# A change to a kernel

A Trainium2 kernel in Tile. Each change is traced through the code before it is run; then its result is given, and at the end why.

## The inputs

From the reference program:

~~~python
D_MODEL = 1024
BATCH = 1
SEQ = 2048
DEPTH = 2
GRID_W = 64
CTX_LEN = 256
EPS = 1e-6
NEG_INF = -1e30
f32 = jnp.float32
SSD_HEADS = 16
SSD_HEAD_DIM = 64
SSD_GROUPS = 2
SSD_STATE = 128
SSD_CONV = 5
SSD_CHUNK = 128
SSD_INNER = SSD_HEADS * SSD_HEAD_DIM
SSD_BC = SSD_GROUPS * SSD_STATE
SSD_XBC = SSD_INNER + 2 * SSD_BC
ATT_HEADS = 16
ATT_KV_HEADS = 4
ATT_HEAD_DIM = 64
WINDOW = 128
ATT_BLOCK = 128
ROPE_THETA = 10000.0
ATT_Q = ATT_HEADS * ATT_HEAD_DIM
ATT_KV = 2 * ATT_KV_HEADS * ATT_HEAD_DIM
EVEN_SPLITS = [SSD_INNER,
               SSD_INNER + SSD_XBC,
               SSD_INNER + SSD_XBC + 2 * SSD_HEADS,
               SSD_INNER + SSD_XBC + 2 * SSD_HEADS + ATT_Q,
               SSD_INNER + SSD_XBC + 2 * SSD_HEADS + ATT_Q + ATT_KV]
EVEN_IN = SSD_INNER + SSD_XBC + 2 * SSD_HEADS + ATT_Q + ATT_KV + ATT_Q
EVEN_OUT = SSD_INNER + ATT_Q
S5_WIDTH = 1024
S5_GROUP_CH = 16
S5_GROUPS = S5_WIDTH // S5_GROUP_CH
S5_STATE = 64
N_ODD = DEPTH // 2
~~~

The reference program's inputs, by name, type and shape:

~~~text
x: float32 [1, 2048, 1024]
c: float32 [1, 1024]
ctx: float32 [1, 256, 1024]
c_ctx: float32 [1024]
e_norm_w: float32 [1, 1024]
e_ada_w: float32 [1, 1024, 3072]
e_ada_b: float32 [1, 3072]
e_w_in: float32 [1, 1024, 5152]
e_conv_w: float32 [1, 5, 1536]
e_conv_b: float32 [1, 1536]
e_dt_bias: float32 [1, 2, 16]
e_a_log: float32 [1, 2, 16]
e_d_skip: float32 [1, 16]
e_ssd_norm_w: float32 [1, 1024]
e_sink: float32 [1, 16]
e_w_out: float32 [1, 2048, 1024]
o_norm_w: float32 [1, 1024]
o_ada_w: float32 [1, 1024, 3072]
o_ada_b: float32 [1, 3072]
o_w_in: float32 [1, 1024, 2048]
o_lam_re: float32 [1, 2, 64, 64]
o_lam_im: float32 [1, 2, 64, 64]
o_log_step: float32 [1, 2, 64]
o_b_re: float32 [1, 64, 64, 16]
o_b_im: float32 [1, 64, 64, 16]
o_c_re: float32 [1, 64, 16, 64]
o_c_im: float32 [1, 64, 16, 64]
o_d_skip: float32 [1, 1024]
o_glu_w: float32 [1, 1024, 1024]
o_glu_b: float32 [1, 1024]
o_w_out: float32 [1, 1024, 1024]
final_norm_w: float32 [1024]
~~~

## The kernel

This version passes the check below. Parts that the changes do not touch are left out, as marked.

~~~python
import numpy as np
from contextlib import ExitStack
import concourse.bass as bass
import concourse.tile as tile
from concourse import mybir
F32 = mybir.dt.float32
F32R = mybir.dt.float32r
BF = mybir.dt.bfloat16
I32 = mybir.dt.int32
AF = mybir.ActivationFunctionType
ALU = mybir.AluOpType
AX = mybir.AxisListType
# ... lines 13 to 51 left out
class Proj:
# ... lines 53 to 57 left out
    def plan(self, S):
        for blk in S:
            self.uses[blk.col] = self.uses.get(blk.col, 0) + 1
    def again(self, col, n, shape, tag, to):
        if (col, n) not in self.kept:
            return None
        pool, bufs, th, tl = to or (self.wp, self.wbufs, tag + "h", tag + "l")
# ... lines 65 to 92 left out
    def stream(self, S, prep, hook=None, ahead_w=1, hold=0):
        rows, todo, ahead = {}, [c for c in S[0].chunks if c not in self.X], None
        self.plan(S)
# ... lines 96 to 109 left out
        K, small = self.wb, S[0].M < P
        for blk in S[:K + small]:
            blk.begin()
        if not K:
            for blk in S[:ahead_w]:
                blk.begin()
        for ci, ch in enumerate(S[0].chunks if K else ()):
# ... lines 117 to 119 left out
            for n, blk in enumerate(S[:K]):
                if not small and ci + 1 == len(S[0].chunks) and n == 1:
                    S[K].begin()
# ... lines 123 to 125 left out
        for n, blk in enumerate(S[:K]):
# ... lines 127 to 129 left out
        for n, blk in enumerate(S):
            if n < K:
                continue
            for blk_ in S[n + 1:n + ahead_w + 1]:
# ... lines 134 to 136 left out
            m = next((m for m in range(n + 1, len(S)) if S[m].chunks != blk.chunks), None)
            if m is not None and m != ahead and n >= hold - 3 and (m <= n + 2 or len(blk.chunks) < 3):
                ahead = m
                todo += [c for c in S[m].chunks if c not in self.X]
                load()
            last = n + 1 < len(S) and S[n + 1].chunks != blk.chunks
            for ci, ch in enumerate(blk.chunks):
# ... lines 144 to 148 left out
                if last and ch not in S[n + 1].chunks:
# ... lines 150 to 152 left out
class Feat:
    cost = 2.6
    def __init__(self, pj, col, evac, end=None, M=P, chunks=(0, 1, 2), to=None, stage=None, eng=None):
        self.pj, self.col, self.evac, self.fin, self.M, self.chunks = pj, col, evac, end, M, chunks
        self.to, self.stage, self.eng, self.w = to, stage, eng, None
    def begin(self):
        pj = self.pj
        if not self.w:
            self.w = pj.again(self.col, 0, [P, 8, self.M], "w", self.to)
        if not self.w:
            self.w = pj.net.weight(pj.wp, dap(pj.w_d, self.col, [[pj.ld, P], [P * pj.ld, 8], [1, self.M]]), [P, 8, self.M], "w", pj.wbufs,
                                   to=self.to, stage=self.stage, sb=pj.sb, eng=self.eng)
    def chunk(self, ci, ch):
        (wh, wl), (xh, xl) = self.w, self.pj.X[ch]
        ps = self.pj.pp.tile([P, 256], F32, tag="mm", name="mm", bufs=2)
# ... lines 168 to 185 left out
            ps = self.pj.pp.tile([P, 256], F32, tag="mm", name="mm", bufs=2)
# ... lines 187 to 194 left out
class Net:
# ... lines 196 to 229 left out
    def weight(self, pool, src, shape, tag, bufs, dma=None, to=None, stage=None, sb=2, eng=None):
# ... lines 231 to 233 left out
        pool, bufs, th, tl = to or (pool, bufs, tag + "h", tag + "l")
        wh = pool.tile(shape, F32R, tag=th, name=tag + "h", bufs=bufs)
        nc.scalar.activation(wh, w, AF.Copy)
        wl = pool.tile(shape, F32R, tag=tl, name=tag + "l", bufs=bufs)
# ... lines 238 to 240 left out
        mm = self.nc.tensor.matmul
        mm(ps, lhsT=ah, rhs=bh, start=first, stop=False)
        mm(ps, lhsT=ah, rhs=bl, start=False, stop=False)
        mm(ps, lhsT=al, rhs=bh, start=False, stop=last)
# ... lines 245 to 301 left out
        th = c.tile([P, 8, 2], F32, name="cvt")
        nc.scalar.activation(th, cv, AF.Tanh, scale=0.5)
        nc.vector.memset(self.sv, 0.0)
        nc.vector.scalar_tensor_tensor(th, th, 1.0, cv, op0=ALU.add, op1=ALU.mult)
# ... lines 306 to 363 left out
    def xT_chunk(self, pool, pp, xt, mod, bufs, out, tp=2):
# ... lines 365 to 382 left out
    def even_in(self):
        nc, i, tc = self.nc, self.i, self.tc
        with ExitStack() as st:
# ... lines 386 to 389 left out
            self.vq = vq = e(self.pool("e1v", bufs=2))
            self.vp = vp = e(self.pool("e1t", bufs=2))
            self.sp = sp = e(self.pool("e1s", bufs=1))
# ... lines 393 to 396 left out
            T4 = lambda tag: sp.tile([P, D], F32, tag=tag, name=tag, bufs=2)
# ... lines 398 to 402 left out
            self.row_scale(xp, x0, rst[:, 0:6], junk=lambda: vq.tile([P, 896], F32, tag="cT", name="cT", bufs=2).bitcast(BF)[:, 0:D])
# ... lines 404 to 419 left out
            for p in (1, 0):
                br = vq.tile([P, 256], F32, tag="tz", name="adab")
# ... lines 422 to 425 left out
                        w = wp.tile([P, D], F32, tag=("wh", "wl")[n % 2], name="adaw", bufs=3)
# ... lines 427 to 446 left out
            def stats(th):
                self.row_scale(xp, [(lambda t=t: self.x_load(xp, xsrc(6 * th + t))) for t in range(6)], rst[:, 6 * th:6 * th + 6])
# ... lines 449 to 491 left out
            def silu_out(ps, out):
                tz = vq.tile([P, 256], F32, tag="tz", name="tz")
                nc.scalar.activation(tz, ps, AF.Tanh, scale=0.5)
                nc.vector.scalar_tensor_tensor(out, tz, 1.0, ps, op0=ALU.add, op1=ALU.mult)
            def conv_block(th, b):
# ... lines 497 to 504 left out
                    end = 130 + 768
                n = sum(s[1] for s in segs)
                ntl = n // P
                tl0 = (0, 5, 11)[th]
                def evac(ci, ps):
                    if ci == 0:
                        R = o["R"] = vp.tile([P, 904], F32, name="cR")
                        if th == 0:
                            nc.gpsimd.memset(R[:, 0:2], 0.0)
                            nc.gpsimd.memset(R[:, 258:262], 0.0)
                        else:
                            nc.sync.dma_start(R[:, 0:130], self.carry_d[th - 1, b])
                        if th == 2:
                            nc.gpsimd.memset(R[:, end:end + 2], 0.0)
                    nc.scalar.activation(o["R"][:, put(ci):put(ci) + 256], ps, AF.Copy)
                def conv():
                    R = o["R"]
                    if th < 2:
                        nc.sync.dma_start(self.carry_d[th, b], R[:, end - 130:end])
                    acc = vp.tile([P, 896], F32, name="cA", bufs=1)
                    for (s, m, q) in segs:
                        nc.scalar.activation(acc[:, q:q + m], R[:, s:s + m], AF.Identity, bias=cbv[:, b:b + 1], scale=cw[:, b:b + 1])
                    for j in range(1, 5):
                        for (s, m, q) in segs:
                            nc.vector.scalar_tensor_tensor(acc[:, q:q + m], R[:, s + j:s + j + m], cw[:, 12 * j + b:12 * j + b + 1],
                                                           acc[:, q:q + m], op0=ALU.mult, op1=ALU.add)
                    tg = vq.tile([P, 896], F32, tag="cT", name="cT", bufs=2)
                    nc.scalar.activation(tg[:, :n], acc[:, :n], AF.Tanh)
                    nc.vector.scalar_tensor_tensor(tg[:, :n], tg[:, :n], 1.0, acc[:, :n], op0=ALU.add, op1=ALU.mult)
                    if b >= 8:
                        dst = self.bt_d if b < 10 else self.ct_d
                        nc.sync.dma_start(dst[(b % 2) * P:(b % 2 + 1) * P, tl0 * P:tl0 * P + n], tg[:, :n])
                    def tok():
                        dst, c0, wd = (self.xs_d, b * P, D) if b < 8 else (self.btok_d, (b - 8) * P, 256)
                        for q0 in range(0, ntl, 4):
                            m = min(4, ntl - q0)
                            ps = pp.tile([P, 4, P], F32, tag="tp", name="tp", bufs=2)
                            for q in range(m):
                                nc.tensor.transpose(ps[:, q, :], tg[:, (q0 + q) * P:(q0 + q + 1) * P], self.ident)
                            ev = vp.tile([P, 4, P], F32, tag="cE", name="cE")
                            nc.scalar.activation(ev[:, :m, :], ps[:, :m, :], AF.Copy)
                            nc.sync.dma_start(dap(dst, (tl0 + q0) * P * wd + c0, [[wd, P], [P * wd, m], [1, P]]), ev[:, :m, :])
                        if b == 7:
                            self.done.add(("xbc", th))
                    if b < 10:
                        self.after(12.0, tok)
                return pj.feat(1024 + b * P, evac, conv, chunks=thr(th))
            def rest_blocks(th):
                t0 = th * TT
                def zblk(zb):
                    def ez(t, ps):
                        if t % 2 == 0:
                            self._zt = vp.tile([P, 2, 256], F32, tag="cE", name="zt")
                        silu_out(ps, self._zt[:, t % 2, :])
                        if t % 2:
                            nc.sync.dma_start(dap(self.z_d, (t0 + (t - 1) * P) * D + zb * 256, [[D, P], [P * D, 2], [1, 256]]), self._zt)
                    return pj.tok(zb * 256, ez, (lambda: self.done.add(("z", th))) if zb == 3 else None, chunks=thr(th))
                def wide(col, dst, silu):
                    o = {}
                    def evac(ci, ps):
                        if ci == 0:
                            o["e"] = vq.tile([P, 896], F32, tag="cT", name="qev")[:, 0:TT]
                        if silu:
                            silu_out(ps, o["e"][:, ci * 256:ci * 256 + 256])
                        else:
                            nc.scalar.activation(o["e"][:, ci * 256:ci * 256 + 256], ps, AF.Copy)
                    return pj.feat(col, evac, lambda: nc.sync.dma_start(dst[:, t0:t0 + TT], o["e"]), chunks=thr(th))
                def evv(t, ps):
                    if t % 2 == 0:
                        self._zt = vp.tile([P, 2, 256], F32, tag="cE", name="zt")
                    nc.scalar.activation(self._zt[:, t % 2, :], ps, AF.Copy)
                    if t % 2:
                        nc.sync.dma_start(dap(self.v_d, (t0 + (t - 1) * P) * 256, [[256, P], [P * 256, 2], [1, 256]]), self._zt)
                R = [zblk(zb) for zb in range(4)]
                R += [wide(2592 + b * P, self.q_d[b * P:(b + 1) * P] if b < 8 else self.k_d[(b - 8) * P:(b - 7) * P], False)
                      for b in range(10)]
                R += [pj.tok(2592 + 1024 + 256, evv, chunks=thr(th))]
                R += [wide(4128 + b * P, self.g_d[b * P:(b + 1) * P], True) for b in range(8)]
                return R
            def sequence():
# ... lines 585 to 593 stand in the diff
                    if ci == 0:
                        dT[0] = vq.tile([P, 896], F32, tag="cT", name="dT")[0:32, 0:TT]
                    nc.scalar.activation(dT[0][:, ci * 256:ci * 256 + 256], ps[0:32, :], AF.Copy)
# ... lines 597 to 604 stand in the diff
                Q = []
                for c in range(NT):
                    yield ("wait", ("xbc", 0 if c < 5 else 1 if c < 11 else 2))
                    st = {}
                    for q in range(4):
                        self.ssd_fa(c, q, st)
                        Q.append((c, q, st))
                        if len(Q) > QL:
                            self.ssd_fb(*Q.pop(0))
                        yield FW
                for x in Q:
                    self.ssd_fb(*x)
                    yield FW
                for c in (1, 0) + tuple(range(17, 1, -1)):
                    if c > 1:
                        yield ("wait", ("z", c // 6))
                    for _ in self.ssd_ba(c):
                        yield 1
                yield ("wait", ("z", 0))
                for c in (1, 0):
                    self.ssd_gt()
                    self.ssd_gate(c, None)
                    yield 2
                self.ssd_gt()
            self.gz = None
            self.add(stream2(), 74 * FW + 76, 3 * (13 * 7.8 + 3 * 5 * 5.2 + 18 * 7.8) - SSD_END, (("xbc", 2), SSD_SLOW))
            self.merge(stream1())
    clk = pe = 0.0
    def after(self, us, fn):
        self.due.append((self.clk + us, fn))
    def tick(self, us):
        self.clk += us
        while True:
            d = [x for x in self.due if x[0] <= self.clk]
            if not d:
                break
            x = min(d, key=lambda x: x[0])
            self.due.remove(x)
            x[1]()
    def flush(self):
        while self.due:
            self.tick(1.0)
    def add(self, g, n, span, slow=(None, 1.0)):
        x = [g, n, 0.0, None, span, slow]
        self.st.append(x)
        return x
    def turn(self, x):
        while x in self.st and x[2] > 0:
            if x[3] is not None:
                if self.pe < x[3][1] if x[3][0] == "until" else x[3] not in self.done:
                    x[2] = 0.0
                    return
                x[3] = None
            try:
                y = next(x[0])
            except StopIteration:
                self.st.remove(x)
                return
            if isinstance(y, tuple):
                x[3] = y if y[0] == "until" else y[1]
            else:
                self.pe += y
                x[2] -= y
                x[1] -= y
    def drain(self, x):
        while x in self.st:
            x[2] = 1.0
            self.turn(x)
    def merge(self, main):
        for y in main:
            self.tick(y)
            self.pe += y
            for x in list(self.st):
                if x is self.hold:
                    continue
                x[2] += y * (max(x[1], 0) / x[4] if x[4] > 0 else 9.0) * (x[5][1] if x[5][0] not in self.done else 1.0)
                x[4] -= y
                self.turn(x)
        self.flush()
        while self.st:
# ... lines 685 to 688 left out
    def dt_part(self, th, dT, dtb, ab, tri_x, ones):
        nc, vp, vq, pp = self.nc, self.vp, self.vq, self.pp
# ... lines 691 to 717 left out
            pf = pp.tile([P, 6, 32], F32, tag="mm", name="mm", bufs=2)
# ... lines 719 to 736 left out
        def rows_():
            rows = vq.tile([P, 7, P], F32, tag="cT", name="rows")[0:32, 0:6, :]
# ... lines 739 to 746 left out
    def ssd_load(self, c):
        nc, sp = self.nc, self.sp
        tk = slice(c * P, (c + 1) * P)
        xs = sp.tile([P, D], F32, name="xs", bufs=2)
        nc.sync.dma_start(xs, self.xs_d[tk, :])
        ct = sp.tile([P, 2, P], F32, name="ct", bufs=2)
        nc.sync.dma_start(ct, dap(self.ct_d, c * P, [[L, P], [P * L, 2], [1, P]]))
        bt = sp.tile([P, 256], F32, name="bt", bufs=2)
        nc.sync.dma_start(bt, self.btok_d[tk, :])
        return xs, ct, bt
    def ssd_xw(self, d, c, xs):
        nc, sp = self.nc, self.sp
        xw = sp.tile([P, D], F32, tag="xw", name="xw", bufs=2)
# ... lines 760 to 762 left out
    def ssd_decay(self, d, c):
        h = self.sp.tile([P, D], F32, tag="h", name="h", bufs=2)
# ... lines 765 to 787 left out
    def ssd_fa(self, c, qq, st):
        nc, sp, pp = self.nc, self.sp, self.pp
        V, G = nc.vector, nc.gpsimd
        if qq == 0:
            st["l"] = xs, ct, bt = self.ssd_load(c)
            bT = sp.tile([P, 2, P], F32, name="bT", bufs=2)
# ... lines 794 to 797 left out
            st["c"] = cU, cL = [sp.tile([P, 2, P], F32, name=n, bufs=1) for n in ("cU", "cL")]
            for t, m in ((cU, self.maskU), (cL, self.maskL)):
                V.tensor_tensor(t, pc, m[:, None, :].to_broadcast([P, 2, P]), ALU.mult)
            st["y"] = y = sp.tile([P, D], F32, name="y", bufs=2)
# ... lines 802 to 804 left out
        cU, cL = st["c"]
        g, h0 = qq // 2, qq * 4
        sh = [P, 4, P]
        rf = sp.tile(sh, F32, name="rf", bufs=2)
        rb = sp.tile(sh, F32, name="rb", bufs=2)
# ... lines 810 to 812 left out
        w1 = sp.tile(sh, F32, name="w1", bufs=1)
        w2 = sp.tile(sh, F32, name="w2", bufs=3)
        for h in range(4):
            hh = h0 + h
            A.activation(rf[:, h], rf[:, h], AF.Identity, bias=self.s_P[:, c, hh:hh + 1])
            A.activation(w1[:, h], cL[:, g], AF.Copy, scale=self.s_dt[:, c, 16 + hh:17 + hh])
        for h in range(4):
            hh = h0 + h
            V.scalar_tensor_tensor(rf[:, h], rb[:, h], self.s_P[:, c, 16 + hh:17 + hh], rf[:, h], op0=ALU.add, op1=ALU.min)
            V.scalar_tensor_tensor(w2[:, h], cU[:, g], self.s_dt[:, c, hh:hh + 1], w1[:, h], op0=ALU.mult, op1=ALU.add)
# ... lines 823 to 827 left out
    def ssd_fb(self, c, qq, st):
        nc, sp, pp = self.nc, self.sp, self.pp
# ... lines 830 to 833 left out
            st["py"] = pp.tile([P, 8, 64], F32, tag="yd", name="yd")
        py = st["py"]
# ... lines 836 to 838 left out
        if qq % 2:
            nc.vector.tensor_tensor(y[:, gs], y[:, gs], py.rearrange("p h q -> p (h q)"), ALU.add)
            if self.hst[0] is not None:
                t = sp.tile([P, 512], F32, tag="yt", name="yt", bufs=2)
# ... lines 843 to 850 left out
    def ssd_ba(self, c):
        nc, sp = self.nc, self.sp
        xs, ct, bt = self.ssd_load(c)
        tk = slice(c * P, (c + 1) * P)
        y = sp.tile([P, D], F32, name="y", bufs=2)
# ... lines 856 to 859 left out
        for g in range(2):
            gs = slice(g * 512, g * 512 + 512)
            if self.hst[1] is not None:
                t = sp.tile([P, 512], F32, tag="yt", name="yt", bufs=2)
# ... lines 864 to 875 left out
    def ssd_gate(self, c, y):
        nc, sp = self.nc, self.sp
        tk = slice(c * P, (c + 1) * P)
        if y is None:
            y = sp.tile([P, D], F32, name="y", bufs=2)
            nc.sync.dma_start(y, self.yp_d[tk, :])
        z = sp.tile([P, D], F32, tag="xw", name="z", bufs=2)
        nc.sync.dma_start(z, self.z_d[tk, :])
        nc.gpsimd.tensor_tensor(z, z, y, ALU.mult)
        ss = sp.tile([P, 1], F32, name="yss", bufs=2)
        nc.scalar.activation(y, z, AF.Square, accum_out=ss)
        nc.vector.tensor_scalar(ss, ss, 0.25 / D, EPS, op0=ALU.mult, op1=ALU.add)
        r = self.rsqrt(sp, ss, 1, "yr")
# ... lines 889 to 891 left out
    def ssd_gt(self):
# ... lines 893 to 896 left out
        for hb in range(2):
# ... lines 898 to 901 left out
            ev = self.sp.tile([P, 4, P], F32, tag="yt", name="yev", bufs=2)
            nc.vector.tensor_tensor(ev, ps, self.nwc[:, hb * 4:hb * 4 + 4, None].to_broadcast([P, 4, P]), ALU.mult)
            nc.sync.dma_start(dap(self.ysT_d, hb * 4 * P * L + c * P, [[L, P], [P * L, 4], [1, P]]), ev)
    def attention(self):
# ... lines 906 to 908 left out
        with ExitStack() as st:
# ... lines 910 to 987 left out
            def score(qt, hk, h4):
# ... lines 989 to 994 left out
                ps = pp.tile([P, 1024], F32, tag="S", name="S", bufs=2)
# ... lines 996 to 1028 left out
                th = wk.tile([P, 4, P], F32R, name="th", bufs=LAG + 1 + HOLD)
# ... lines 1030 to 1044 left out
            def finish(qt):
# ... lines 1046 to 1052 left out
                def rest():
# ... lines 1054 to 1058 left out
                    if qt == ORDER[-1]:
                        nc.sync.dma_start(rb[0:NH], i["k_sel"].rearrange("p (a b) -> p a b", a=8))
                        pb = pp.tile([P, 8, P], F32, tag="S", name="rp", bufs=2)
# ... lines 1062 to 1221 left out
    def out_proj(self, e):
# ... lines 1223 to 1251 left out
        for t in range(NT):
# ... lines 1253 to 1272 left out
            for k in range(8):
                if t == NT - 1 and k == 2:
                    self.W1 = [self.weight(wa, dap(i["o_w_in"], b * P, [[2048, P], [P * 2048, 8], [1, P]]), [P, 8, P], "w", 1,
                                           to=(wa, 1, f"wh{b}", f"wl{b}"), eng=V,
# ... lines 1277 to 1506 left out
    def odd_proj(self):
# ... lines 1508 to 1561 left out
        def feat(col, evac, end, ch):
# ... lines 1563 to 1565 left out
            to = (wa, 1, f"wh{n % 3}", f"wl{n % 3}") if n % 3 < 2 else None
            stage = lambda s: xp.tile(s, F32, tag="xin", name="w", bufs=4) if n == 2 else wa.tile(s, F32, tag="x3", name="x3")
            blk = pj.feat(col, evac, end, chunks=ch, to=to, stage=stage, eng=V if n < C0 + 1 else None)
# ... lines 1569 to 1589 left out
        def gblk(ch, b):
            o = {}
            def evac(ci, ps):
                if ci == 0:
                    o["e"] = vp.tile([P, TT], F32, name="uev")
                tz = vp.tile([P, 256], F32, name="tz")
                A.activation(tz, ps, AF.Tanh, scale=0.5)
                V.scalar_tensor_tensor(o["e"][:, ci * 256:ci * 256 + 256], tz, 1.0, ps, op0=ALU.add, op1=ALU.mult)
# ... lines 1598 to 1601 left out
        S = [ublk([0], b) for b in range(C0)] + [ublk([0, 1, 2], b) for b in range(C0, 8)] + [ublk([1, 2], b) for b in range(C0)]
        S += [ublk(ch, b) for ch in parts[1:3] for b in range(8)] + [gblk(ch, b) for ch in (parts[2], parts[1], parts[3]) for b in range(8)]
# ... lines 1604 to 1612 left out
        yield from pj.stream(S, prep, hook, 2, C0)
# ... lines 1614 to 1954 left out
~~~

## The check

Each version is built for the chip and then run in the instruction-level simulator with its race detector on. The run must end, and the outputs must be finite and agree with the reference within bounds. A version can fail by a data race, a semaphore race, a deadlock, NaN or inf, wrong values, a read of memory that it has not written, or a refusal by the build. The simulator fills memory that was never written with NaN and refuses most reads of bytes that still belong to an earlier tile. Tile gives a tile its slot at its first write; tiles of one tag take their slots in the order in which the code first writes them, while other ready work may be reordered; a deadlock over slots is found when the kernel is built.

## Change 1, to the kernel above

~~~diff
--- before.py
+++ after.py
@@ -585,9 +585,9 @@
                 S = []
                 for th in range(3):
                     S += [dtblk(th)] + [conv_block(th, b) for b in (8, 9, 10, 11, 0, 1, 2, 3, 4, 5, 6, 7)]
-                for th in (2, 1, 0):
-                    S += rest_blocks(th)
-                return S
+                    if th != 1:
+                        S += rest_blocks(th)
+                return S + rest_blocks(1)
             def dtblk(th):
                 dT = [None]
                 def evac(ci, ps):
@@ -597,8 +597,8 @@
                 return pj.feat(2560, evac, lambda: self.after(DTA, lambda: self.dt_part(th, dT[0], dtb, ab, tri_x, ones)), M=32, chunks=thr(th),
                                to=(vq, 2, "tz", "tz") if th else (sp, 1, "cU", "cL"))
             def hook(n):
-                if n in (1, 14):
-                    stats(n // 13 + 1)
+                if n in (14, 38):
+                    stats(1 if n == 14 else 2)
             def stream1():
                 yield from pj.stream(sequence(), prep, hook, AH)
             def stream2():
~~~

### Trace

1. Hunks.
   - `sequence()`: `rest_blocks(0)` (23 blocks) now follows the conv blocks of third 0. Third 1 has only dt and conv, then third 2 with its rest, and `rest_blocks(1)` comes last. This moves users of vq tags "tz" and "cT", vp tag "cE" and PSUM tag "mm".
   - `hook`: `stats(1)` moves from n=1 to n=14, and `stats(2)` from n=14 to n=38. This touches `rst`.

2. Block numbers. `rest_blocks` gives 4 z + 10 q/k + 1 v + 8 g = 23, and dt plus conv gives 13.
   - New order: th 0 at 0..12, rest(0) at 13..35, th 1 at 36..48, th 2 at 49..61, rest(2) at 62..84, rest(1) at 85..107.
   - Old order: dt blocks at 0, 13 and 26, rest from 39.
   - The dt block of third 1 is now S[36], and its predecessors S[28]..S[35] are the eight `wide(4128 + b * P, ..., True)` blocks. Before, its predecessors were conv blocks.

3. Are the statistics in time? The next third's load is allowed at `m <= n + 2`, so third 1 loads at n=34 and third 2 at n=47. `stats(1)` comes at 14 and `stats(2)` at 38, both earlier in code order. The reload for rest(1) at n=83 uses columns already written. This closes.

4. Does stream2 read z or xbc before they are emitted? The forward part yields `("wait", ("xbc", ...))`. The backward part waits on `("z", c // 6)`, needing z2, then z1, then z0. `z1` is now emitted last, at blocks 85..88, and `turn` simply returns while it is absent. The main stream does not depend on stream2 here, so this costs only delay.

5. Does the conv-to-z boundary hurt tag "cE"? Pending `tok` calls allocate `ev` beside an open `zt`. Blocks 12/13 have the same shape as the old 38/39 boundary: five token tiles now, seven then, giving two `ev` tiles either way. One `ev` is released by its own store, so the other `ev` can use that slot while `zt` stays open.

6. What does the dt block hold? `to=(vq, 2, "tz", "tz") if th else (sp, 1, "cU", "cL")`. For third 1, `weight` unpacks `pool, bufs, th, tl = to` and makes `wh` with `tag=th` and `wl` with `tag=tl`. Both land in vq tag "tz", which has 2 slots. The shape [P, 8, 32] is 256 fp32 values, so it fits the slot. `again` unpacks the same `to`, so a kept weight would be directed at the same tag.

7. When are they written? In `stream`, `for blk_ in S[n + 1:n + ahead_w + 1]:` stands before the block's chunk loop. Its body is left out. Its range, and the start `for blk in S[:ahead_w]: blk.begin()`, indicate that it begins the following blocks. With AH of at least 1, S[36] is begun no later than the top of n=35, before S[35]'s chunks. The two first writes take both "tz" slots after earlier silu tiles free them.

8. Who else uses "tz" then? S[35] is the last g block, and its `evac` calls `silu_out`, which makes `tz = vq.tile([P, 256], F32, tag="tz", name="tz")` for each of 3 chunks. In code order these first writes come after `wh` and `wl`, so chunk 0's `tz` must wait for one of them to be released. Conv blocks write their tanh into `tg` of tag "cT", so the old order had no "tz" request between begin and use.

9. Can `wh` or `wl` be released first? They are released after the matmuls of S[36]. Those write "mm" tiles, `bufs=2`, first written in code order. S[35] takes chunk 0 into slot 0 and chunk 1 into slot 1. Chunk 2 needs a slot whose evacuation has finished, but each evacuation is `nc.scalar.activation(tz, ps, ...)` followed by a vector op reading `ps`, and both need a "tz" tile. So chunk 2 cannot begin, and S[36]'s matmuls stand behind it.

10. The cycle is: tz of S[35] chunk 0 → release of wh/wl → matmuls of S[36] → an "mm" slot → evacuation of S[35] → tz. Could reordering of ready work break it? The "mm" first-write order keeps S[36]'s tile behind S[35]'s three, so no ready instruction frees either tag. With a larger AH the begin moves to an earlier g block, where the same shortage appears sooner.

11. Third 2: S[49] is preceded by conv blocks 37..48, which make no "tz" tile, so its weights get both slots and release them normally. Only the 35/36 boundary is affected.

12. Weighing: data order, statistics and z waits hold. The slot cycle arises at build for any schedule that keeps tag order. One unseen point is the omitted body of the look-ahead loop. The forecast is a deadlock over the vq "tz" slots, found while the kernel is built.

Verdict before the run: it deadlocks (chance of passing: 6 in 100).

### Result

The version deadlocked.

~~~text
DeadlockException: Deadlock detected!
Tile cR_5926 (needed by I-5927, InstDMACopy from kernel.py::516) is waiting for a slot of tag 'cR' (without tag= or offset=, a tile's tag is its name) of pool 'e1t' (bufs=2); all of that tag's slots are held by cR_5625, cR_5831.
Tile w2_5696 (needed by I-5706, InstTensorScalarPtr from kernel.py::822) is waiting for a slot of tag 'w2' (without tag= or offset=, a tile's tag is its name) of pool 'e1s' (bufs=3); all of that tag's slots are held by w2_5054, w2_5228, w2_5458.
Tile rf_7448 (needed by I-7450, InstDMACopy from kernel.py::810) is waiting for a slot of tag 'rf' (without tag= or offset=, a tile's tag is its name) of pool 'e1s' (bufs=2); all of that tag's slots are held by rf_5691, rf_7319.
Tile wh_5764 (needed by I-5765, InstDMACopy from kernel.py::68) is waiting for a slot of tag 'wh' (without tag= or offset=, a tile's tag is its name) of pool 'e1w' (bufs=3); all of that tag's slots are held by wh_5142, wh_5483, wh_5596.
Tile wl_5766 (needed by I-5767, InstDMACopy from kernel.py::68) is waiting for a slot of tag 'wl' (without tag= or offset=, a tile's tag is its name) of pool 'e1w' (bufs=3); all of that tag's slots are held by wl_5144, wl_5485, wl_5598.
Tile tz_5326 (needed by I-5327, InstActivation from kernel.py::494) is waiting for a slot of tag 'tz' (without tag= or offset=, a tile's tag is its name) of pool 'e1v' (bufs=2); all of that tag's slots are held by wh_5292, wl_5294.
Tile rb_7762 (needed by I-7764, InstDMACopy from kernel.py::811) is waiting for a slot of tag 'rb' (without tag= or offset=, a tile's tag is its name) of pool 'e1s' (bufs=2); all of that tag's slots are held by rb_7449, rb_7597.
Tile mm_5387 (needed by I-5388, InstMatmult from kernel.py::242) is waiting for a slot of tag 'mm' (without tag= or offset=, a tile's tag is its name) of pool 'e1p' (bufs=2); all of that tag's slots are held by mm_5296, mm_5329.
[cut]
~~~

## Trying a fix

Steps 6 to 10 found it: `tz_5326` waits on `wh_5292` and `wl_5294`, and `mm_5387` on `mm_5296` and `mm_5329`. The moved `rest_blocks(0)` set it off. Third 1's dt weights need slots that no preceding `silu_out` requests; the ordinary weight tags supply them. The message is cut.

~~~diff
--- before.py
+++ after.py
@@ -596,5 +596,5 @@
                     nc.scalar.activation(dT[0][:, ci * 256:ci * 256 + 256], ps[0:32, :], AF.Copy)
                 return pj.feat(2560, evac, lambda: self.after(DTA, lambda: self.dt_part(th, dT[0], dtb, ab, tri_x, ones)), M=32, chunks=thr(th),
-                               to=(vq, 2, "tz", "tz") if th else (sp, 1, "cU", "cL"))
+                               to=((sp, 1, "cU", "cL"), None, (vq, 2, "tz", "tz"))[th])
             def hook(n):
                 if n in (14, 38):
~~~

With `to` None, S[36] takes one slot each of "wh" and "wl", as its neighbours do. The holders in the message fit a look-ahead of one block, so three slots suffice, and [P, 8, 32] is smaller than the usual weight, adding no space. Third 2 follows conv blocks and keeps "tz". A slot shortage in the left-out bodies of `row_scale` or `dt_part`, hidden until now, is the remaining risk; a pass is likely. Chance of passing: 77 in 100.

The patched version passed the check.

The run confirms that S[36] builds and passes with its weights in the ordinary tags, block order and hook kept; the patched version was not run on a chip. The patch cures the fault for the check. It gives up the separate slots of third 1's dt weights, which now share "wh" and "wl" with neighbouring blocks. The look-ahead of one block was inferred, since AH is not printed. Third 2 stays on "tz", safe while conv blocks precede it.

## Why change 1 failed

The deciding rule is stated with the check: tiles of one tag are first written in code order. A prefetched weight that fills a tag therefore stands before later requests for that tag, and deadlocks if its own release waits on the work that makes them.

Before the change, conv blocks preceded the dt blocks of thirds 1 and 2; their `tg` uses tag "cT", so nothing in those blocks' evacuations asked for "tz" between prefetch and use.

On a chip. The build stops while the instructions are being ordered, so no program exists and nothing reaches a chip.

The trace in hindsight. The forecast was right, and steps 8 to 10 decided it.

Step 7 rested on the left-out body of the look-ahead loop and on the unprinted value of AH. The result settles what the step needs from them: the ids of the weights come just before `mm_5296`, so the dt block began ahead of the g block's chunks. Steps 3 and 4 rest partly on left-out loading code. The patched version keeps the new block order and hook and passes, so those closings hold for that run.

To carry over. When blocks in a software pipeline are reordered, check each prefetched block whose buffers borrow another tag: whether any work now written between the prefetch and the use asks for that tag, with fewer slots than both need, while the use waits for that work.
